# A change to a kernel

A Trainium2 kernel in raw Bass. Each change is traced through the code before it is run; then its result is given, and at the end why.

## The inputs

From the reference program:

~~~python
D_MODEL = 1024
BATCH = 1
SEQ = 512
DEPTH = 2
MEM_LEN = 256
EPS = 1e-6
POS_OFFSET_MAX = 1024
N_GROUPS_MIX = 4
GROUP_W = 256
D_MIX = N_GROUPS_MIX * GROUP_W
MLA_HEADS = 4
MLA_Q_RANK = 256
MLA_KV_RANK = 128
MLA_NOPE = 64
MLA_ROPE = 32
MLA_QK_DIM = MLA_NOPE + MLA_ROPE
MLA_V = GROUP_W // MLA_HEADS
ROPE_THETA = 10000.0
Q_BLOCK = 128
POOL_WINDOWS = (2, 4, 8, 16)
POOL_GROUP = GROUP_W // len(POOL_WINDOWS)
SWA_HEADS = 4
SWA_KV_HEADS = 2
SWA_HEAD_DIM = GROUP_W // SWA_HEADS
SWA_WINDOW = 128
CONV_W = 3
CONV_CH = GROUP_W
A_COLS = MLA_Q_RANK + MLA_KV_RANK + MLA_ROPE
B_COLS = GROUP_W
C_COLS = (SWA_HEADS + 2 * SWA_KV_HEADS) * SWA_HEAD_DIM
D_COLS = 3 * CONV_CH
IN_COLS = A_COLS + B_COLS + C_COLS + D_COLS
XA_HEADS = 4
XA_HEAD_DIM = 64
N_EXPERT_GROUPS = 4
EXPERTS_PER_GROUP = 8
N_EXPERTS = N_EXPERT_GROUPS * EXPERTS_PER_GROUP
TOP_K = 2
D_EXPERT = 256
MOE_BLOCK = 256
kernel_name = "hybrid_parallel_heads_mla_pool_swa_conv_hmoe"
~~~

The reference program's inputs, by name, type and shape:

~~~text
x: float32 [1, 512, 1024]
mem: float32 [1, 256, 1024]
positions: int32 [1, 512]
norm_mix: float32 [2, 1024]
w_in: float32 [2, 1024, 1952]
mla_g_cq: float32 [2, 256]
mla_w_uq: float32 [2, 256, 384]
mla_g_ckv: float32 [2, 128]
mla_w_ukv: float32 [2, 128, 512]
mla_g_q: float32 [2, 96]
mla_g_k: float32 [2, 96]
pool_w: float32 [2, 4, 64, 64]
pool_scale: float32 [2, 256]
swa_g_q: float32 [2, 64]
swa_g_k: float32 [2, 64]
swa_sinks: float32 [2, 4]
conv_w: float32 [2, 3, 256]
conv_b: float32 [2, 256]
mix_out_norm: float32 [2, 1024]
w_mix_out: float32 [2, 1024, 1024]
norm_xa: float32 [2, 1024]
norm_mem: float32 [2, 1024]
xa_w_q: float32 [2, 1024, 256]
xa_w_kv: float32 [2, 1024, 512]
xa_g_q: float32 [2, 64]
xa_g_k: float32 [2, 64]
xa_w_o: float32 [2, 256, 1024]
norm_ffn: float32 [2, 1024]
w_group: float32 [2, 1024, 4]
b_group: float32 [2, 4]
w_expert: float32 [2, 1024, 32]
b_expert: float32 [2, 32]
w_gate: float32 [2, 32, 1024, 256]
w_up: float32 [2, 32, 1024, 256]
w_down: float32 [2, 32, 256, 1024]
~~~

## The kernel

This version passes the check below. Parts that the changes do not touch are left out, as marked.

~~~python
from contextlib import ExitStack
from itertools import cycle
import concourse.bass as bass
from concourse import mybir
import math
import numpy as np
ALU = mybir.AluOpType
ACT = mybir.ActivationFunctionType
F32 = mybir.dt.float32
F32R = mybir.dt.float32r
BF16 = mybir.dt.bfloat16
I32 = mybir.dt.int32
U32 = mybir.dt.uint32
AX_X = mybir.AxisListType.X
P = 128
SEQ = 512
D = 1024
DEPTH = 2
KD = D // P
NT = SEQ // P
# ... lines 21 to 37 left out
NE = 32
# ... lines 39 to 41 left out
PAIRS = NE // 2
OVF = 24
# ... lines 44 to 64 left out
def pack_params(a):
# ... lines 66 to 69 left out
    out = np.zeros((DEPTH, P, PACKED), np.float32)
    for l in range(DEPTH):
# ... lines 72 to 96 left out
        both = np.concatenate([np.asarray(a["w_group"][l]), np.asarray(a["w_expert"][l])], axis=1)
        put("w_rt", 0, both.reshape(P, KD * 36))
        both = np.concatenate([np.asarray(a["b_group"][l]), np.asarray(a["b_expert"][l])])
# ... lines 100 to 102 left out
def gate_up_pairs(gate, up):
    shape = (DEPTH, PAIRS, 2, P, 2, KD // 2, FF)
    both = np.stack([np.asarray(gate).reshape(shape), np.asarray(up).reshape(shape)], axis=6)
    return np.ascontiguousarray(both.transpose(0, 1, 4, 3, 2, 5, 6, 7)).reshape(DEPTH, PAIRS, 2, P, 2, KD * FF)
def down_pairs(down):
    by_pair = np.asarray(down).reshape(DEPTH, PAIRS, 2, P, 2 * D).transpose(0, 1, 3, 2, 4)
    return np.ascontiguousarray(by_pair)
class Banks:
# ... lines 111 to 115 left out
    def use(self, name, bank, frees=1):
# ... lines 117 to 119 left out
        self.order.append(name)
# ... lines 121 to 146 left out
def dense_plan(units):
# ... lines 148 to 288 left out
    b.use(("rank",), 1)
# ... lines 290 to 299 left out
def moe_plans():
    head, step, eve, tail = Banks(), Banks(), Banks(), Banks()
    for half in range(HALVES):
        for c in range(KD):
            head.use(("sorted", half, c), (c + KD // 2) % KD)
# ... lines 305 to 333 left out
def build(nc, a, out):
# ... lines 335 to 338 left out
    with ctx:
# ... lines 340 to 426 left out
        begun = at("begun", [P, OVF, NE], BF16, late + 14336)
# ... lines 428 to 434 left out
        hh = at("hh", [P, FF], F32, late + 5120)
        over = at("over", [P, 2 * P], F32, late + 6144)
        hhT = at("hhT", [P, 2, P], F32, late + 6144)
        late += 7168
        assert late == o - 8192
        def small(name, shape, dt=F32):
            nonlocal o
            n = int(np.prod(shape[1:])) * (2 if dt == BF16 else 4)
            got = at(name, shape, dt, o)
            o += -(-n // 32) * 32
            return got
        ident = small("ident", [P, P])
        ident16 = small("ident16", [P, P], BF16)
        mask16 = small("mask16", [P, 2, P], BF16)
        before16, causal16 = mask16[:, 0], mask16[:, 1]
        earlier16 = small("earlier16", [P, P], BF16)
        ones16 = small("ones16", [P, P], BF16)
        iota = small("iota", [P, SEQ])
        ones = small("ones", [P, 2])
        cossin = small("cossin", [P, 2, NT, 16])
        inv_n = small("inv_n", [P, 2, 16])
# ... lines 456 to 461 stand in the diff
        def held(name, width):
            return packed[:, PACKED_AT[name]:PACKED_AT[name] + width]
        gains = held("gains", 4 * KD).rearrange("p (i c) -> p i c", c=KD)
        g_out = held("g_out", KD)
        g_cq = held("g_cq", 3)
        g_rope = held("g_rope", 2 * ROPE).rearrange("p (i d) -> p i d", i=2)
        g_qk = held("g_qk", 6)
        pool_w = held("pool_w", 2 * P).rearrange("p (m n) -> p m n", m=2)
        conv_w = held("conv_w", 6).rearrange("p (k c) -> p k c", k=3)
        conv_b = held("conv_b", 2)
        sinks = held("sinks", 4)
        w_rt = held("w_rt", KD * 36).rearrange("p (c n) -> p c n", c=KD)
        b_rt = held("b_rt", 36)
        pool_s = held("pool_s", 4)
        o += -(-4 * PACKED // 32) * 32
        stat = small("stat", [P, 32])
        rsq_h = small("rsq_h", [P, 32])
        rsq_t = small("rsq_t", [P, 32])
        ssq_x = small("ssq_x", [P, NT])
        ssq_q = small("ssq_q", [P, NT])
        lg = small("lg", [P, NT, 36])
# ... lines 483 to 506 left out
        ovf = small("ovf", [P, 2 + 4 * OVF], I32)
        ovf_f = small("ovf_f", [P, 2])
        assert base + o <= 229368, base + o
        ps = ctx.enter_context(nc.psum_tensor("ps", [P, 8, 512], F32))
        S = {n: ctx.enter_context(nc.semaphore(n)) for n in (*LAYER_COUNTS, *MOE_COUNTS)}
# ... lines 512 to 533 left out
        def mjob(l, p, name):
# ... lines 535 to 538 left out
            bank, n, before = plan.job[name]
            def base(kind):
                h, s_, m, t = ((b.full if kind == "full" else b.free)[bank] for b in (head, step, eve, tail))
                ahead = 0 if first else h + (PAIRS - 3) * s_ + m if last else h + (p - 1) * s_
                return l * (h + (PAIRS - 3) * s_ + m + t) + ahead
            return bank, base("full") + n, base("free") + before
# ... lines 545 to 548 left out
        def emptied(eng, l, name, frees=1):
            bank, _, before = dense.job[name]
            eng.wait_ge(bank_free[bank], l * dense.free[bank] + before + 1 + frees)
# ... lines 552 to 560 left out
        def memptied(eng, l, p, name):
            bank, _, before = mjob(l, p, name)
            eng.wait_ge(moe_free[bank], before + 2)
# ... lines 564 to 595 left out
        def _(sp):
# ... lines 597 to 623 left out
            for l in range(DEPTH):
# ... lines 625 to 653 left out
                load_pair(l, 1, 1)
                def next_gate_up(p, parity):
                    wait_apart(sp, S["gu_half"], mdone(l, p - 2, "gu_half", 1))
                    load_gate_up(l, p, parity, 0)
                    multiplied(l, p - 2, ("gu",))
                    load_gate_up(l, p, parity, 1)
                def next_down(p, parity):
                    multiplied(l, p - 2, ("down", 1))
                    load_down(l, p, parity)
                next_gate_up(2, 0)
                with sp.Fori(1, PAIRS // 2 - 1) as i:
                    next_gate_up(2 * i + 1, 1)
                    next_down(2 * i, 0)
                    next_gate_up(2 * i + 2, 0)
                    next_down(2 * i + 1, 1)
                next_gate_up(PAIRS - 1, 1)
                next_down(PAIRS - 2, 0)
                next_down(PAIRS - 1, 1)
                if l < DEPTH - 1:
                    wait_apart(sp, S["params_free"], l + 2)
                    sp.dma_start(packed[:, 0:GAINS_WIDTH], packed_d[:, l + 1, 0:GAINS_WIDTH]).then_inc(gains_in, 16)
# ... lines 675 to 682 stand in the diff
                        with sp.If(q > 0):
                            wait_apart(sp, ovf_pe, (before + q) * OVF_PE)
                        row, j = l * PAIRS + e // 2, e % 2
                        for half in range(2):
                            sp.dma_start(wgu[0][:, half, 0].rearrange("p c u n -> p (c u n)"),
                                         expert_rows(wgu_d[half], row, j)).then_inc(ovf_w, 16)
                        sp.dma_start(wdn[0][:, 0].rearrange("p c n -> p (c n)"),
                                     expert_rows(wd_d, row, j)).then_inc(ovf_w, 16)
                    wait_apart(sp, ovf_pe, (before + n_ovf) * OVF_PE)
                multiplied(l, PAIRS - 2, ("down", 1))
            n_ovf = sp.value_load(ovf[0:1, 0:1], min_val=0, max_val=OVF - 1)
            with sp.If(n_ovf > 0):
                sp.wait_ge(S["layer_done"], DEPTH + 1)
            for t, finals, added in ((3, 1, 0), (1, 2, 0), (2, 3, 2), (0, 3, 3)):
                sp.wait_ge(S["x_final"], finals)
                if added:
                    sp.wait_ge(comb_added, added)
                sp.dma_start(out_d[:, t], X[:, t]).then_inc(x_out, 16)
            sp.wait_ge(x_out, NT * 16)
        @block.gpsimd
        def _(pool):
            pool.memset(ident[:], 0.0)
            pool.drain()
            pool.affine_select(out=ident[:], in_=ident[:], compare_op=ALU.not_equal, fill=1.0,
# ... lines 707 to 709 left out
            pool.iota(iota[:], pattern=[[1, SEQ]], base=0, channel_multiplier=0, allow_small_or_imprecise_dtypes=True)
            pool.iota(slot_0[:], pattern=[[0, 1]], base=0, channel_multiplier=1, allow_small_or_imprecise_dtypes=True)
# ... lines 712 to 714 left out
            pool.memset(ones[:], 1.0)
            pool.tensor_copy(ident16[:], ident[:])
# ... lines 717 to 730 left out
            table, low = rt[:, 2, 0:4 * OVF], rt[:, 2, 4 * OVF:5 * OVF]
            expert, first, second, split = (table[:, k * OVF:(k + 1) * OVF] for k in range(4))
            first_from, split_from, second_from = rt[:, 0, 0:NE], rt[:, 0, NE:2 * NE], rt[:, 4, NE:2 * NE]
            base_, behind = iota[:, 1:1 + OVF], rt[:, 0, 2 * NE:2 * NE + OVF]
# ... lines 735 to 742 left out
            def tile_sums(dst, of):
                combined(passed, begun[:], of.unsqueeze(1).to_broadcast([P, OVF, NE]), ALU.mult)
# ... lines 745 to 781 left out
            def slot_ranks():
                rank = rt[:, 0].rearrange("p (t e) -> p t e", t=NT)
                later = rank[:, NT // HALVES:NT]
# ... lines 785 to 798 left out
            def overflow_table():
                combined(ovf_f[:, 1:2], ovf_f[:, 1:2], ovf_f[:, 0:1], ALU.add)
                tiles = iota[:, 0:OVF].unsqueeze(2).to_broadcast([P, OVF, NE])
                pool.drain()
                combined(passed, row(6).unsqueeze(1).to_broadcast([P, OVF, NE]), tiles, ALU.subtract)
                combined(begun[:], row(3).unsqueeze(1).to_broadcast([P, OVF, NE]), tiles, ALU.subtract)
# ... lines 805 to 829 left out
                nc.gpsimd.tensor_copy(ovf[:, 0:2], ovf_f[:])
                nc.gpsimd.tensor_copy(ovf[:, 2:], table)
                pool.drain()
                pool.nop().then_inc(S["route_ready"], 1)
            for l in range(DEPTH):
# ... lines 835 to 864 left out
                if l == DEPTH - 1:
# ... lines 866 to 872 left out
        def _(act):
# ... lines 874 to 928 left out
            for l in range(DEPTH):
# ... lines 930 to 1130 left out
                cross_output(2)
                logits(0)
                cross_turned(3)
                route_squares(l, 0)
                cross_output(3)
                route_squares(l, 1)
                route_squares(l, 2)
                logits(1)
                route_squares(l, 3)
                logits(2)
                logits(3)
                act.wait_ge(S["x_rstd"], done(l, "x_rstd", 2))
                full(act, l, ("wo", NT - 1, 1))
                for t in range(NT):
                    copy(xhi[:, t], X[:, t], scale=rstd_x[:, t:t + 1]).then_inc(S["xhi_ready"], 1)
                act.wait_ge(S["exp_arg"], done(l, "exp_arg", 1))
                nc.scalar.activation(rt[:, 10, 0:NT * NG], rt[:, 10, 0:NT * NG], ACT.Exp)
                nc.scalar.activation(rt[:, 11, 0:NT], rt[:, 11, 0:NT], ACT.Exp)
                act.drain()
                act.nop().then_inc(S["exp_done"], 1)
                act.wait_ge(S["rank_read"], done(l, "rank_read", 1))
                copy(rt[:, 0:2].rearrange("p a b -> p (a b)"),
# ... lines 1153 to 1158 stand in the diff
                    copy(xw[:, :, j, 0:SLOTS], xgT[:, :, bass.ds(s0, SLOTS)])
                def second_span(e):
                    s1 = act.value_load(spans[0:1, bass.ds(e + NE, 1)], min_val=0, max_val=2 * SEQ)
                    n0 = act.value_load(spans[0:1, bass.ds(e + 2 * NE, 1)], min_val=0, max_val=SLOTS)
                    return s1, n0
                def from_second(j, span, chunks=slice(0, KD)):
                    s1, n0 = span
                    copy(xw[:, chunks, j, bass.ds(n0, SLOTS)], xgT[:, chunks, bass.ds(s1, SLOTS)])
                def first_windows(chunks, signal):
                    act.drain()
                    for j in range(2):
                        from_second(j, second_spans[j], chunks)
                    act.drain()
                    act.nop().then_inc(S[signal], 1)
                for half in range(HALVES):
                    if half == 1:
# ... lines 1175 to 1180 stand in the diff
                            from_first(j, first_spans[j])
                    for c in range(0, KD, 2):
                        bank = mfull(act, l, 0, ("sorted", half, c))
                        copy(xgT[:, c, half * SEQ:(half + 1) * SEQ], bank, scale=gains[:, 2, c:c + 1]
                             ).then_inc(mfreed(("sorted", half, c)), 1)
# ... lines 1186 to 1195 stand in the diff
                    nc.scalar.activation(silu[:], bank[:, 0:FF], ACT.Silu).then_inc(mfreed(("gu",)), 1)
                    act.drain()
                    act.nop().then_inc(S["silu_ready"], 1)
                    if ahead:
                        for j in range(2):
                            from_first(j, firsts[j])
                        act.drain()
                        for j in range(2):
                            from_second(j, seconds[j])
                        act.drain()
                        act.nop().then_inc(S["xw_ready"], 1)
                def high_parts(p, parity):
                    for h in range(2):
                        bank, n, _ = mjob(l, p, ("down", h))
                        wait_apart(act, moe_full[bank], n)
                        bank = ps[:, bank, :]
                        copy(yhi[:, parity, h * 512:(h + 1) * 512], bank, scale=ws[:, bass.ds(p, 1)]
                             ).then_inc(mfreed(("down", h)), 1)
                        act.drain()
                        act.nop().then_inc(S["yhi_ready"], 1)
                def hidden_turned(p):
                    bank = mfull(act, l, p, ("hhT",))
                    copy(hhT[:], bank[:, 0:2 * P].rearrange("p (c m) -> p c m", c=2)).then_inc(mfreed(("hhT",)), 1)
                    act.drain()
                    act.nop().then_inc(S["hhT_ready"], 1)
                def step_(p, parity, ahead):
                    gated(p, ahead)
                    act.wait_ge(S["ws_ready"], done(l, "ws_ready", 1))
                    high_parts(p - 1, 1 - parity)
# ... lines 1225 to 1237 stand in the diff
                    copy(places[:, k], bank).then_inc(mfreed(("places", k)), 1)
                    act.drain()
                    act.nop().then_inc(S["places_ready"], 1)
                with act.Fori(0, PAIRS // 2 - 1) as i:
                    step_(2 * i + 1, 1, True)
# ... lines 1243 to 1249 stand in the diff
                    for k, n in enumerate(BY_POOL):
                        bank = mfull(act, l, PAIRS - 1, ("last comb", n))
                        copy(comb[:, k], bank).then_inc(mfreed(("last comb", n)), 1)
# ... lines 1253 to 1258 stand in the diff
                        s1 = act.value_load(ovf[0:1, bass.ds(q + 2 + 2 * OVF, 1)], min_val=0, max_val=2 * SEQ)
                        n0 = act.value_load(ovf[0:1, bass.ds(q + 2 + 3 * OVF, 1)], min_val=0, max_val=SLOTS)
                        act.wait_ge(ovf_pe, tile * OVF_PE + 1)
                        copy(xw[:, :, 0, 0:SLOTS], xgT[:, :, bass.ds(s0, SLOTS)])
                        act.drain()
                        copy(xw[:, :, 0, bass.ds(n0, SLOTS)], xgT[:, :, bass.ds(s1, SLOTS)]).then_inc(ovf_act, 1)
                        act.wait_ge(ovf_pe, tile * OVF_PE + 2)
                        nc.scalar.activation(silu[0:SLOTS], ps[0:SLOTS, 4, 0:FF], ACT.Silu).then_inc(ovf_act, 1)
                        act.wait_ge(ovf_pe, tile * OVF_PE + 4)
                        act.wait_ge(ovf_dve, tile * OVF_DVE + 3)
                        copy(yhi[0:SLOTS, 0].rearrange("p (h n) -> p h n", h=2), ps[0:SLOTS, 6:8, :],
                             scale=wsq[0:SLOTS]).then_inc(ovf_act, 1)
        @block.vector
        def _(dve):
            tt, ts, stt = nc.vector.tensor_tensor, nc.vector.tensor_scalar, nc.vector.scalar_tensor_tensor
            def signal(name):
                dve.drain()
                dve.nop().then_inc(S[name], 1)
            def mean_eps(dst, src, n):
                ts(dst, src, 1.0 / n, EPS, ALU.mult, ALU.add)
            def rsqrt(dst, v, n):
# ... lines 1280 to 1394 left out
            def positions_turned():
# ... lines 1396 to 1423 left out
                for c in range(2):
                    stt(inv_n[:, c], iota[:, 0:16], 1.0, inv_n[:, c], ALU.add, ALU.min)
                dve.drain()
                nc.vector.reciprocal(inv_n[:], inv_n[:])
                ts(past[:, 0:7], iota[:, 1:8], float(SLOTS), None, ALU.mult)
# ... lines 1429 to 1432 left out
                ts(descending[:], iota[:, 0:NE], -1.0, 2.0 * NE, ALU.mult, ALU.add)
                dve.drain()
            for l in range(DEPTH):
# ... lines 1436 to 1529 left out
                def pooled(m):
                    dve.wait_ge(S["u_ready"], done(l, "u_ready", m + 1))
                    src, spare, width = V0, [V1, V2], 1
                    wins = []
                    for k in range(2 * m + 2):
                        dst = spare[k % 2]
# ... lines 1536 to 1539 left out
                        wins.append(dst)
# ... lines 1541 to 1765 left out
                tt(rt[:, 7:9].rearrange("p k (t e) -> p k t e", t=NT),
                   iota[:, 0:NE].unsqueeze(1).unsqueeze(1).to_broadcast(shape),
# ... lines 1768 to 1785 left out
                bank = full(dve, l, ("rank",))
# ... lines 1787 to 1797 left out
                rank = r32(0)
# ... lines 1799 to 1804 left out
                def one_hot(t):
# ... lines 1806 to 1809 left out
                    ts(hot, iota[:], place[:, 0, t:t + 1], None, ALU.is_equal)
                    dve.drain()
                    stt(hot, iota[:], place[:, 1, t:t + 1], hot.bitcast(F32), ALU.is_equal, ALU.add)
                    signal("G_ready")
                def sorted_gain(half):
                    for c in range(1, KD, 2):
                        bank = mfull(dve, l, 0, ("sorted", half, c))
                        ts(xgT[:, c, half * SEQ:(half + 1) * SEQ], bank, gains[:, 2, c:c + 1], None,
                           ALU.mult).then_inc(mfreed(("sorted", half, c)), 1)
                        signal("xgT_dve")
                def tiles_past():
# ... lines 1821 to 1831 left out
                    stt(row(2), row(3), float(NE - 1), iota[:, 0:NE], ALU.add, ALU.subtract)
                def padded_places():
                    ts(r32(5), rank, float(SLOTS), None, ALU.is_ge)
# ... lines 1835 to 1837 left out
                    tt(r32(5), r32(5), iota[:, 0:NE].unsqueeze(1).to_broadcast([P, NT, NE]), ALU.add)
                    dve.drain()
                    stt(r32(5), r32(5), float(SLOTS), rank, ALU.mult, ALU.add)
# ... lines 1841 to 1856 left out
                def placed():
                    ts(all_ones[:], iota[:, 0:P], 0.0, 1.0, ALU.mult, ALU.add)
                    nc.vector.tensor_copy(slot[:], slot_0[:])
                    signal("srel_ready")
                def ranks_shown():
                    for quarter in range(4):
                        _, first_slot = row_place(quarter)
                        shape = [P, 2 * NT, WINDOW]
                        tt(ranked[:, :, quarter * WINDOW:(quarter + 1) * WINDOW],
                           iota[:, first_slot:first_slot + WINDOW].unsqueeze(1).to_broadcast(shape),
# ... lines 1867 to 1918 left out
                low_part(2)
                sorted_gain(0)
                low_part(3)
                one_hot(3)
                dve.wait_ge(S["ranks_kept"], done(l, "ranks_kept", 1))
                tiles_past()
                dve.drain()
                sorted_gain(1)
                padded_places()
                placed()
                chosen(rank_k, rank)
                token_weights()
                ranks_shown()
                signal("params_free")
                hidden(0)
                slot_weights()
                dve.wait_ge(S["places_ready"], done(l, "places_ready", 2))
                spread(0)
                hidden(1)
                low_parts(0, 0)
                with dve.Fori(0, PAIRS // 2 - 1) as i:
                    step_(2 * i + 2, 0)
# ... lines 1941 to 1947 stand in the diff
                if l < DEPTH - 1:
                    for half in range(2):
                        added(PAIRS - 1, "last comb", half)
                else:
                    added(PAIRS - 1, "last comb", 0, (3, 1))
                    for t in (3, 1, 2):
                        added(PAIRS - 1, "last comb", 1, (t,))
# ... lines 1955 to 1960 stand in the diff
                        def tile_step():
                            dve.drain()
                            dve.nop().then_inc(ovf_dve, 1)
                        dve.drain()
                        for t in range(NT):
                            io = iota[:, 0:SLOTS]
                            ts(W1[:, 0:SLOTS], io, srel[:, 0, t:t + 1], None, ALU.is_equal)
                            ts(W1[:, SLOTS:2 * SLOTS], io, srel[:, 1, t:t + 1], None, ALU.is_equal)
                            dve.drain()
                            tt(Gq[:, t], W1[:, 0:SLOTS], W1[:, SLOTS:2 * SLOTS], ALU.add)
                            ts(W1[:, 2 * SLOTS:3 * SLOTS], W1[:, 0:SLOTS], wk[:, 0, t:t + 1], None, ALU.mult)
                            dve.drain()
                            stt(Gw[:, t], W1[:, SLOTS:2 * SLOTS], wk[:, 1, t:t + 1], W1[:, 2 * SLOTS:3 * SLOTS],
                                ALU.mult, ALU.add)
                            dve.drain()
                        ts(srel[:], srel[:], -float(SLOTS), None, ALU.add)
                        tile_step()
                        dve.wait_ge(ovf_pe, tile * OVF_PE + 1)
                        nc.vector.tensor_copy(Wq[0:SLOTS], ps[0:SLOTS, 1, :])
                        tile_step()
                        nc.vector.tensor_copy(wsq[0:SLOTS], ps[0:SLOTS, 2, 0:1])
# ... lines 1982 to 1997 left out
                                xh = X[:, n // 2, (n % 2) * 512:(n % 2 + 1) * 512]
                                tt(xh, ps[:, n % 4, :], xh, ALU.add)
                            tile_step()
                signal("layer_done")
        @block.tensor
        def _(pe):
            mm = nc.tensor.matmul
            opened = []
            def bank_of(l, name):
                opened.append(name)
                bank, _, before = dense.job[name]
                pe.wait_ge(bank_free[bank], l * dense.free[bank] + before + 1)
                return ps[:, bank, :]
            def filled(name):
                return bank_full[dense.job[name][0]]
            def mbank_of(l, p, name):
                bank, _, before = mjob(l, p, name)
                pe.wait_ge(moe_free[bank], before + 1)
                return ps[:, bank, :]
            def mfilled(name):
                return moe_full[(step if name in step.job else head if name in head.job else tail).job[name][0]]
# ... lines 2019 to 2024 stand in the diff
                    tile = xn[:, t % 2]
                else:
                    name = ("x1_updated", "x2_updated")[s - 1]
                    pe.wait_ge(S[name], done(l, name, t + 1))
                    tile = X[:, t]
                for h in range(2):
                    bank = bank_of(l, ("xT", s, t, h))
                    for c in range(4):
                        last = flip(bank[:, c * P:(c + 1) * P], tile[:, 4 * h + c::KD])
                    last.then_inc(filled(("xT", s, t, h)), 1)
            def tokens(l, name, lhs, t, w, c0, c1, n=0):
                bank = bank_of(l, name)
                for c in range(KD):
                    last = mm(bank[:, n:n + c1 - c0], lhs[:, c, t * P:(t + 1) * P], w[:, c, c0:c1],
                              start=c == 0, stop=c == KD - 1)
                last.then_inc(filled(name), 1)
            def channels(l, name, w, c0, beside=None):
                bank = bank_of(l, name)
                other = bank_of(l, beside[0]) if beside and beside[0] else None
                for c in range(KD):
                    last = mm(bank, w[:, c, c0:c0 + P], hT[:, c, :], start=c == 0, stop=c == KD - 1)
# ... lines 2046 to 2049 left out
            def score(l, unit):
# ... lines 2051 to 2056 left out
                def opened_bank(k):
                    banks[k] = bank_of(l, ("S", unit, k))
                    if kind == "swa":
                        mask = mask16[:, 2 - nk:].rearrange("p b n -> p (b n)").unsqueeze(1).to_broadcast([P, per, L])
                        mm(banks[k].rearrange("p (a n) -> p a n", a=per)[:, :, 0:L], ident16[:], mask,
                           start=True, stop=False)
                def scored(k, i):
# ... lines 2064 to 2066 left out
                    if kind == "mla":
                        last = mm(s, qTA[0:QK, 2 * pair + h, q], kTA[0:QK, 2 * pair + h, 0:L], start=True, stop=False)
                        last = mm(s[:, L - P:L], ident16[:], causal16, start=False, stop=True)
                    elif kind == "swa":
                        last = mm(s, qTC[rows, pair, q], kTC[rows, (t + 1) * P - L:(t + 1) * P],
                                  start=False, stop=i == per - 1)
                    else:
                        last = mm(s, qTx[rows, t % 2, pair, :], kTx[rows, pair, 0:L], start=True, stop=True)
# ... lines 2075 to 2087 left out
            def turn(l, unit, u, pr):
# ... lines 2089 to 2092 left out
                for k in range(banks):
                    bank = bank_of(l, ("T", unit, k))
# ... lines 2095 to 2100 left out
            def output(l, unit, u, pt):
# ... lines 2102 to 2105 left out
                bank = bank_of(l, name) if opens_output(unit) else ps[:, dense.job[name][0], :]
                heads = unit_heads(unit)
                for pair in sorted({pair for pair, _ in heads}):
                    for j in range(nk):
                        for h in range(2):
# ... lines 2111 to 2114 left out
                            elif kind == "swa":
# ... lines 2116 to 2118 left out
                            last = mm(bank[h * HD:(h + 1) * HD, pair * P:(pair + 1) * P], v,
# ... lines 2120 to 2122 left out
            def sums(bank, n, sq, tiles):
                for t in tiles:
                    last = mm(bank[:, n:n + 1], sq[:, t * P:(t + 1) * P], ones[:, 0:1], start=True, stop=True)
# ... lines 2126 to 2128 left out
            for l in range(DEPTH):
# ... lines 2130 to 2134 left out
                for i in range(NM):
                    pe.wait_ge(mem_in[i], (l + 1) * 16)
                    for h in range(2):
                        given_back(dense.job["memT", i, h][0])
                        bank = bank_of(l, ("memT", i, h))
# ... lines 2140 to 2143 left out
                for i in range(NM):
# ... lines 2145 to 2148 left out
                    bank = bank_of(l, ("kvx", i))
                    for c in range(KD):
                        if c % 4 == 0:
                            pe.wait_ge(w_kv_in[2 * c // KD], (l + 1) * 16)
                        last = mm(bank, hmT[:, c, i * P:(i + 1) * P], w_kv[:, c, :], start=c == 0, stop=c == KD - 1)
# ... lines 2154 to 2163 left out
                for i in range(NM):
                    pe.wait_ge(S["kx_ready"], done(l, "kx_ready", i + 1))
                    bank = bank_of(l, ("kxT", i))
# ... lines 2167 to 2172 left out
                for t in range(NT):
                    pe.wait_ge(S["qC_ready"], done(l, "qC_ready", t + 1))
                    bank = bank_of(l, ("cT", t))
# ... lines 2176 to 2181 left out
                def latent_sums(bank, c):
                    for t in range(2 * c, min(2 * c + 2, NT)):
                        q = slice(t * P, (t + 1) * P)
                        mm(bank[:, 2 * t:2 * t + 1], sqA[:, 0, q], ones[:, 0:1], start=True, stop=True)
                        last = mm(bank[:, 2 * t + 1:2 * t + 2], sqA[:, 2, q], ones[:, 0:1], start=True, stop=True)
# ... lines 2187 to 2189 left out
                def heads(t):
                    q = slice(t * P, (t + 1) * P)
                    bank = bank_of(l, ("qA", t))
                    mm(bank[:, 0:384], cqT[:, 0, q], w_uq[:, 0, :], start=True, stop=False)
                    mm(bank[:, 0:384], cqT[:, 1, q], w_uq[:, 1, :], start=False, stop=True
                       ).then_inc(filled(("qA", t)), 1)
                    bank = bank_of(l, ("kvA", t))
                    mm(bank, cqT[:, 2, q], w_ukv[:], start=True, stop=True).then_inc(filled(("kvA", t)), 1)
                def pool_map(m):
                    pe.wait_ge(S["pooled_ready"], done(l, "pooled_ready", m + 1))
                    bank = bank_of(l, ("pool", m))
                    mm(bank, pool_w[:, m, :], windowed[m][:], start=True, stop=True
                       ).then_inc(filled(("pool", m)), 1)
                def heads_transposed(t):
                    pe.wait_ge(S["qkA_ready"], done(l, "qkA_ready", t + 1))
                    bank = bank_of(l, ("qAT", t))
# ... lines 2206 to 2208 left out
                    bank = bank_of(l, ("kAT", t))
# ... lines 2210 to 2212 left out
                def between(n):
# ... lines 2214 to 2239 left out
                    if n == 7:
                        channels(l, ("D", 4), ring0, P)
                        pe.wait_ge(S["sqS_joined"], done(l, "sqS_joined", 1))
                        bank = bank_of(l, ("stY", 0))
                        sums(bank, 8, sqS[:, 0], range(NT))
                    if n == 8:
# ... lines 2246 to 2254 left out
                        bank = bank_of(l, ("stY", 1))
# ... lines 2256 to 2271 left out
                def mix(t, *items):
                    for k in items:
# ... lines 2274 to 2278 left out
                        bank = bank_of(l, ("mix", t, g, h))
                        w = (ring1, ring0)[h]
                        for j in range(2):
                            c = 2 * g + j
                            last = mm(bank, yT[:, c, t * P:(t + 1) * P], w[:, c, 0:512], start=j == 0, stop=j == 1)
# ... lines 2284 to 2302 left out
                def query_transposed(t):
                    pe.wait_ge(S["qx_ready"], done(l, "qx_ready", t + 1))
                    bank = bank_of(l, ("qxT", t))
# ... lines 2306 to 2317 left out
                def project(t, h):
# ... lines 2319 to 2321 left out
                    bank = bank_of(l, ("wo", t, h))
                    for c in range(2):
                        last = mm(bank, oTx[:, t % 2, c, :], w_o[:, c, h * 512:(h + 1) * 512], start=c == 0, stop=c == 1)
                    last.then_inc(filled(("wo", t, h)), 1)
                def route(t):
                    pe.wait_ge(S["hT2_ready"], done(l, "hT2_ready", 2 * t + 2))
                    bank = bank_of(l, ("route", t))
                    for c in range(KD):
                        last = mm(bank[:, 0:36], hT[:, c, t * P:(t + 1) * P], w_rt[:, c, :],
                                  start=c == 0, stop=c == KD - 1)
                    last.then_inc(filled(("route", t)), 1)
                def tail_sums():
                    pe.wait_ge(S["sqM_joined"], done(l, "sqM_joined", 3))
                    bank = bank_of(l, ("stY", 2))
# ... lines 2336 to 2361 left out
                query(3)
                cross_turn(1)
                query_transposed(3)
                project(0, 0)
                cross_output(1)
                project(0, 1)
                cross_score(3)
                project(1, 0)
                cross_turn(2)
                project(1, 1)
                cross_output(2)
                transpose_tile(l, 2, 0)
                project(2, 0)
                route(0)
                cross_turn(3)
                project(2, 1)
                cross_output(3)
                transpose_tile(l, 2, 1)
                project(3, 0)
                transpose_tile(l, 2, 2)
                project(3, 1)
                route(1)
# ... lines 2384 to 2391 stand in the diff
                    for j in range(first, t + 1):
                        mm(bank[:, t * NE:(t + 1) * NE], (earlier16 if j == t else ones16)[:], M16[:, j, :],
                           start=j == first, stop=j == t)
                for half in range(HALVES):
                    for j in range(per):
                        mm(bank[:, (NT + half) * NE:(NT + half + 1) * NE], ones16[:], M16[:, half * per + j, :],
                           start=j == 0, stop=j == per - 1)
                for half in range(HALVES):
# ... lines 2400 to 2405 stand in the diff
                    wait_apart(pe, S["xhi_ready"], done(l, "xhi_ready", t + 1))
                    pe.wait_ge(S["G_ready"], done(l, "G_ready", t + 1))
                    hot = G[:, t % 3]
                    if inner == 0:
                        for c in range(KD):
                            mm(mbank_of(l, 0, ("sorted", half, c)), xhi[:, t, c::KD], hot, start=True, stop=False)
                    wait_apart(pe, S["xlo_ready"], done(l, "xlo_ready", t + 1))
                    for c in range(KD):
                        bank = ps[:, head.job["sorted", half, c][0], :]
                        if inner > 0:
                            mm(bank, xhi[:, t, c::KD], hot, start=False, stop=False)
                        last = mm(bank, xlo[:, t, c::KD], hot, start=False, stop=inner == per - 1)
                        if inner == per - 1:
                            last.then_inc(mfilled(("sorted", half, c)), 1)
                    if inner < per - 1:
                        last.then_inc(S["G_used"], 1)
                def bring_back(p, what, half, parity, opens=True, closes=True):
                    c = slice(half * 512, (half + 1) * 512)
                    owner = PAIRS - 1 if what in ("late comb", "last comb") else p
                    for r in range(3):
                        if r == 2:
                            wait_apart(pe, S["one_window"], mdone(l, p, "one_window", 2 * half + 2))
                        for part, y in enumerate((yhi, ylo)):
                            for window, t in enumerate(ROUNDS[r]):
                                first, final = r < 2 and part == 0 and opens, r > 0 and part == 1
                                name = (what, (t, half))
                                bank = mbank_of(l, owner, name) if first else ps[:, mjob(l, owner, name)[0], :]
                                rows = slice(window * HALF, (window + 1) * HALF)
                                last = mm(bank, Wt[rows, parity, t * P:(t + 1) * P], y[rows, parity, c],
# ... lines 2435 to 2441 left out
                def slot_places():
                    pe.wait_ge(S["place_ready"], done(l, "place_ready", 1))
                    for k in range(2):
                        bank = mbank_of(l, 0, ("places", k))
                        mm(bank, all_ones[:], diag[:, NT * k:NT * (k + 1), :], start=True, stop=True
                           ).then_inc(mfilled(("places", k)), 1)
                def slot_weights():
                    pe.wait_ge(S["ranked_ready"], done(l, "ranked_ready", 1))
                    bank = mbank_of(l, 0, ("wslot",))
                    for g in range(2 * NT):
                        weighed = rt[:, 13 + g // NT, (g % NT) * NE:(g % NT + 1) * NE]
                        last = mm(bank[:, 0:NE], ranked[:, g, :], weighed, start=g == 0, stop=g == 2 * NT - 1)
                    last.then_inc(mfilled(("wslot",)), 1)
                def gate_up(p, parity, used):
# ... lines 2456 to 2460 left out
                    bank = mbank_of(l, p, ("gu",))
                    for c in range(KD):
# ... lines 2463 to 2466 left out
                        for j in range(2):
                            r = slice(j * SLOTS, (j + 1) * SLOTS)
                            last = mm(bank[r], xw[:, c, j, 0:SLOTS], wgu[parity][:, 2 * c // KD, j, c % (KD // 2)],
# ... lines 2470 to 2473 left out
                def hidden_turned(p):
                    pe.wait_ge(S["hh_ready"], mdone(l, p, "hh_ready", 1))
                    bank = mbank_of(l, p, ("hhT",))
# ... lines 2477 to 2479 left out
                def down(p, parity, used):
                    pe.wait_ge(dn_in[parity], (l * (PAIRS // 2) + used) * 16 + 16)
                    pe.wait_ge(S["hhT_ready"], mdone(l, p, "hhT_ready", 1))
                    for h in range(2):
                        bank = mbank_of(l, p, ("down", h))
                        for c in range(2):
                            for quarter in range(4):
                                j, first_slot = row_place(quarter)
                                slots = slice(j * SLOTS + first_slot, j * SLOTS + first_slot + WINDOW)
                                last = mm(bank[quarter * WINDOW:(quarter + 1) * WINDOW], hhT[:, c, slots],
# ... lines 2490 to 2497 left out
                    bring_back(p - 2, "comb", 1, parity)
                    hidden_turned(p)
                gate_up(0, 0, 0)
                slot_places()
                slot_weights()
                hidden_turned(0)
                gate_up(1, 1, 0)
                down(0, 0, 0)
                hidden_turned(1)
                with pe.Fori(0, PAIRS // 2 - 1) as i:
                    step_(2 * i + 2, 0, i + 1, i)
                    step_(2 * i + 3, 1, i + 1, i + 1)
                pe.wait_ge(S["ylo_ready"], mdone(l, PAIRS - 2, "ylo_ready", 2))
                pe.wait_ge(S["Wt_ready"], mdone(l, PAIRS - 2, "Wt_ready", 1))
                bring_back(PAIRS - 2, "late comb", 0, 0)
                down(PAIRS - 1, 1, PAIRS // 2 - 1)
                bring_back(PAIRS - 2, "last comb", 1, 0, closes=False)
                pe.wait_ge(S["Wt_ready"], mdone(l, PAIRS - 1, "Wt_ready", 1))
                pe.wait_ge(S["ylo_ready"], mdone(l, PAIRS - 1, "ylo_ready", 1))
                bring_back(PAIRS - 1, "last comb", 0, 1)
                pe.wait_ge(S["ylo_ready"], mdone(l, PAIRS - 1, "ylo_ready", 2))
                wait_apart(pe, S["kept_open"], done(l, "kept_open", 2))
# ... lines 2520 to 2527 stand in the diff
                        for t in range(NT):
                            flip(ps[0:SLOTS, 1, t * P:(t + 1) * P], Gq[:, t].bitcast(F32))
                        for t in range(NT):
                            last = mm(ps[0:SLOTS, 2, 0:1], Gw[:, t], ones[:, 0:1], start=t == 0, stop=t == NT - 1)
                        last.then_inc(ovf_pe, 1)
                        pe.wait_ge(ovf_w, (tile + 1) * 48)
                        pe.wait_ge(ovf_act, tile * OVF_ACT + 1)
                        for c in range(KD):
                            last = mm(ps[0:SLOTS, 4, :], xw[:, c, 0, 0:SLOTS], wgu[0][:, 2 * c // KD, 0, c % (KD // 2)],
                                      start=c == 0, stop=c == KD - 1)
                        last.then_inc(ovf_pe, 1)
                        wait_apart(pe, ovf_dve, tile * OVF_DVE + 4)
                        for c in range(2):
                            last = flip(ps[:, 5, c * SLOTS:(c + 1) * SLOTS], hh[0:SLOTS, c::2])
                        last.then_inc(ovf_pe, 1)
                        pe.wait_ge(ovf_dve, tile * OVF_DVE + 5)
                        for h in range(2):
                            for c in range(2):
                                last = mm(ps[0:SLOTS, 6 + h, :], hhT[:, c, 0:SLOTS], wdn[0][:, 0, c, h * 512:(h + 1) * 512],
                                          start=c == 0, stop=c == 1)
                        last.then_inc(ovf_pe, 1)
                        pe.wait_ge(ovf_dve, tile * OVF_DVE + 6)
                        for part in range(2):
                            if part:
                                pe.wait_ge(ovf_dve, tile * OVF_DVE + 7)
                            for n in range(4 * part, 4 * part + 4):
                                w = Wq[0:SLOTS, (n // 2) * P:(n // 2 + 1) * P]
                                c = slice((n % 2) * 512, (n % 2 + 1) * 512)
                                mm(ps[:, n % 4, :], w, yhi[0:SLOTS, 0, c], start=True, stop=False)
                                last = mm(ps[:, n % 4, :], w, ylo[0:SLOTS, 1, c], start=False, stop=True)
                            last.then_inc(ovf_pe, 1)
                    wait_apart(pe, ovf_dve, (before + n_ovf) * OVF_DVE)
            assert opened == DEPTH * dense.order, "the plan's order is the program's"
# ... lines 2561 to 2580 left out
~~~

## The check

Each version is built for the chip and then run in the instruction-level simulator with its race detector on. The run must end, and the outputs must be finite and agree with the reference within bounds. A version can fail by a data race, a semaphore race, a deadlock, NaN or inf, wrong values, a read of memory that it has not written, or a refusal by the build. The simulator fills memory that was never written with NaN and refuses most reads of bytes that still belong to an earlier tile.

## Change 1, to the kernel above

~~~diff
--- before.py
+++ after.py
@@ -456,6 +456,7 @@
         inv_w = small("inv_w", [P, 2])
         past = small("past", [P, 8])
         descending = small("descending", [P, NE])
+        silu_table = small("silu_table", [P, 1])
         kTx = small("kTx", [P, 2, MEM])
         vX = small("vX", [P, NM, GW])
         packed = at("packed", [P, PACKED], F32, o)
@@ -675,8 +676,8 @@
                     sp.dma_start(packed[:, GAINS_WIDTH:], packed_d[:, l + 1, GAINS_WIDTH:]).then_inc(packed_in, 16)
                 wait_apart(sp, S["route_ready"], l + 2)
                 n_ovf = sp.value_load(ovf[0:1, 0:1], min_val=0, max_val=OVF - 1)
-                before = sp.value_load(ovf[0:1, 1:2], min_val=0, max_val=DEPTH * OVF)
                 with sp.If(n_ovf > 0):
+                    before = sp.value_load(ovf[0:1, 1:2], min_val=0, max_val=DEPTH * OVF)
                     multiplied(l, PAIRS - 2, ("down", 1))
                     with sp.Fori(0, n_ovf) as q:
                         e = sp.value_load(ovf[0:1, bass.ds(q + 2, 1)], min_val=0, max_val=NE - 1)
@@ -1153,6 +1154,7 @@
                      ps[:, dense.job["rank",][0], 0:2 * NT * NE]).then_inc(freed(("rank",)), 1)
                 act.drain()
                 act.nop().then_inc(S["rank_kept"], 1)
+                nc.scalar.activation(silu_table[:], ones[:, 0:1], ACT.Silu)
                 def first_span(e):
                     return act.value_load(spans[0:1, bass.ds(e, 1)], min_val=0, max_val=2 * SEQ)
                 def from_first(j, s0):
@@ -1175,6 +1177,7 @@
                         wait_apart(act, S["spans_ready"], done(l, "spans_ready", 1))
                         first_spans = [first_span(j) for j in range(2)]
                         second_spans = [second_span(j) for j in range(2)]
+                        next_firsts = [first_span(2)]
                         act.wait_ge(S["xgT_dve"], done(l, "xgT_dve", KD // 2))
                         wait_apart(act, S["G_used"], done(l, "G_used", 2))
                         for j in range(2):
@@ -1186,10 +1189,13 @@
                         act.drain()
                         act.nop().then_inc(S["xgT_act"], 1)
                         if half == 1 and c == KD // 2 - 2:
+                            next_firsts.append(first_span(3))
                             wait_apart(act, S["xgT_dve"], done(l, "xgT_dve", 3 * KD // 4))
                             first_windows(slice(0, KD // 2), "xw_half")
-                def gated(p, ahead):
-                    if ahead:
+                def gated(p, ahead, spans_of_next=None):
+                    if spans_of_next:
+                        firsts, seconds = spans_of_next
+                    elif ahead:
                         firsts = [first_span(2 * p + 2 + j) for j in range(2)]
                         seconds = [second_span(2 * p + 2 + j) for j in range(2)]
                     bank = mfull(act, l, p, ("gu",))
@@ -1225,13 +1231,15 @@
                     hidden_turned(p)
                 wait_apart(act, S["xgT_dve"], done(l, "xgT_dve", KD))
                 first_windows(slice(KD // 2, KD), "xw_ready")
+                next_seconds = [second_span(2)]
                 act.wait_ge(S["srel_ready"], done(l, "srel_ready", 1))
                 for k in range(2):
                     for t in range(NT):
                         copy(diag[:, k * NT + t], ident[:], scale=srel[:, k, t:t + 1])
                 act.drain()
                 act.nop().then_inc(S["place_ready"], 1)
-                gated(0, True)
+                next_seconds.append(second_span(3))
+                gated(0, True, (next_firsts, next_seconds))
                 hidden_turned(0)
                 for k in range(2):
                     bank = mfull(act, l, 0, ("places", k))
@@ -1243,7 +1251,6 @@
                     step_(2 * i + 2, 0, True)
                 wait_apart(act, S["route_ready"], l + 2)
                 n_ovf = act.value_load(ovf[0:1, 0:1], min_val=0, max_val=OVF - 1)
-                before = act.value_load(ovf[0:1, 1:2], min_val=0, max_val=DEPTH * OVF)
                 step_(PAIRS - 1, 1, False)
                 high_parts(PAIRS - 1, 1)
                 if l == DEPTH - 1:
@@ -1253,6 +1260,7 @@
                         act.drain()
                         act.nop().then_inc(comb_kept, 1)
                 with act.If(n_ovf > 0):
+                    before = act.value_load(ovf[0:1, 1:2], min_val=0, max_val=DEPTH * OVF)
                     with act.Fori(0, n_ovf) as q:
                         tile = before + q
                         s0 = act.value_load(ovf[0:1, bass.ds(q + 2 + OVF, 1)], min_val=0, max_val=2 * SEQ)
@@ -1941,7 +1949,6 @@
                     step_(2 * i + 3, 1)
                 wait_apart(dve, S["route_ready"], l + 2)
                 n_ovf = dve.value_load(ovf[0:1, 0:1], min_val=0, max_val=OVF - 1)
-                before = dve.value_load(ovf[0:1, 1:2], min_val=0, max_val=DEPTH * OVF)
                 added(PAIRS - 1, "late comb", 0)
                 spread(1)
                 low_parts(PAIRS - 1, 1)
@@ -1955,6 +1962,7 @@
                         signal("x_final")
                     dve.wait_ge(comb_added, len(BY_POOL))
                 with dve.If(n_ovf > 0):
+                    before = dve.value_load(ovf[0:1, 1:2], min_val=0, max_val=DEPTH * OVF)
                     ts(srel[:], srel[:], -float(NE * SLOTS), None, ALU.add)
                     with dve.Fori(0, n_ovf) as q:
                         tile = before + q
@@ -2019,6 +2027,9 @@
             def flip(out_, in_):
                 k = in_.shape[0]
                 return nc.tensor.transpose(out_, in_, ident[0:k, 0:k])
+            def pause(bank, n):
+                for k in range(n):
+                    mm(bank[:, 2 * NT * NE:512], ident[:], iota[:, 2 * NT * NE:512], start=True, stop=True)
             def transpose_tile(l, s, t):
                 if s == 0:
                     pe.wait_ge(S["xn_ready"], done(l, "xn_ready", t + 1))
@@ -2384,8 +2395,9 @@
                 transpose_tile(l, 2, 3)
                 route(2)
                 route(3)
+                bank = bank_of(l, ("rank",))
+                pause(bank, 10)
                 pe.wait_ge(S["M_ready"], done(l, "M_ready", 1))
-                bank = bank_of(l, ("rank",))
                 per = NT // HALVES
                 for t in range(NT):
                     first = t // per * per
@@ -2400,6 +2412,7 @@
                     n = NT + HALVES + half
                     last = mm(bank[:, n * NE:(n + 1) * NE], ones16[:], M16[:, half * per, :], start=True, stop=True)
                 last.then_inc(filled(("rank",)), 1)
+                pause(bank, 6)
                 pe.wait_ge(S["rank_kept"], done(l, "rank_kept", 1))
                 for t in range(NT):
                     half, inner = t // per, t % per
@@ -2520,8 +2533,8 @@
                 bring_back(PAIRS - 1, "last comb", 1, 1, opens=False)
                 wait_apart(pe, S["route_ready"], l + 2)
                 n_ovf = pe.value_load(ovf[0:1, 0:1], min_val=0, max_val=OVF - 1)
-                before = pe.value_load(ovf[0:1, 1:2], min_val=0, max_val=DEPTH * OVF)
                 with pe.If(n_ovf > 0):
+                    before = pe.value_load(ovf[0:1, 1:2], min_val=0, max_val=DEPTH * OVF)
                     with pe.Fori(0, n_ovf) as q:
                         tile = before + q
                         wait_apart(pe, ovf_dve, tile * OVF_DVE + 1)
~~~

### Trace

1. The hunks in order.
- H1: new SBUF tensor `silu_table` [P,1] F32; `o` grows by 32 bytes.
- H2 (SP): the `before` load from `ovf[0:1, 1:2]` moves inside `If(n_ovf > 0)`.
- H3 (ACT): a Silu from `ones[:, 0:1]` into `silu_table`, after the `rank_kept` signal.
- H4, H5 (ACT): early loads `first_span(2)`, `first_span(3)` from `spans`.
- H5 also: `gated` takes `spans_of_next`.
- H6 (ACT): early loads `second_span(2)`, `second_span(3)`, handed to `gated(0, True, ...)`.
- H7, H8 (ACT), H9, H10 (DVE): the `before` load moves inside the `If`.
- H11 (PE): `pause(bank, n)`, n matmuls `ident` x `iota[:, 256:512]` into `bank[:, 256:512]`.
- H12 (PE): `bank_of(l, ("rank",))` moves above the `M_ready` wait; `pause(bank, 10)` between them.
- H13 (PE): `pause(bank, 6)` after `last.then_inc(filled(("rank",)), 1)`.
- H14 (PE): the `before` load moves inside the `If`.

2. Operands of `pause`. `2 * NT * NE` = 2·4·32 = 256. The output is 128 partitions x 256 fp32 columns, bytes 1024 to 2047 of one bank; `b.use(("rank",), 1)` puts it in bank 1. `ident` is [128,128] F32 and `iota[:, 256:512]` is [128,256] F32, both SBUF, with K = 128 on both. The output is fp32 PSUM inside one 512-column bank, so the instruction is legal. Pool writes both inputs at its start (`memset`/`affine_select`, `iota`). The values 256 to 511 are finite. The wait that orders PE behind the `iota` write is in lines left out.

3. First pause, `pause(bank, 10)`. Does it write bank 1 while its previous user still reads it? `bank_of` issues `pe.wait_ge(bank_free[bank], l * dense.free[bank] + before + 1)` and the pause follows that wait, so the earlier job's readers have freed the bank.
Does the move change `opened`? No other `bank_of` lies between the old and new position, so `opened == DEPTH * dense.order` holds.
Can the earlier wait hang? Both waits precede the rank matmuls before and after; only their order on PE swaps, and the pause increments nothing another engine needs.

4. Accumulation bits after the first pause. The rank groups write columns t·32 for t = 0..3 (0 to 127), then (4+half)·32 (128 to 191), then n = NT + HALVES + half. The ACT copy takes 256 columns = 8 groups of 32 = NT + 2·HALVES, which gives HALVES = 2, per = 2 and n = 6, 7 (192 to 255). Each group opens with `start=j == first`, `start=j == 0` or `start=True`, and closes before the next opens. All ten pause matmuls stand before the first group, so no open group has its bits cleared.

5. Second pause, `pause(bank, 6)`. `bank` is still bank 1. The PE order is: last rank matmul with `then_inc(filled(("rank",)), 1)`, six matmuls into `ps[:, 1, 256:512]`, then `pe.wait_ge(S["rank_kept"], ...)`. No wait stands between the increment and the six writes.
The increment releases DVE at `bank = full(dve, l, ("rank",))`, which then reads bank 1 (its reading lines are left out). ACT waits `rank_read` and runs `copy(rt[:, 0:2]..., ps[:, dense.job["rank",][0], 0:2 * NT * NE]).then_inc(freed(("rank",)), 1)`: a printed read of bank 1, all 128 partitions, columns 0 to 255.

6. Is that ACT read ordered against the six writes? Its printed chain is: rank matmul → `bank_full[1]` → DVE → `rank_read` → ACT copy. None of the six pause matmuls carries an increment, and no later PE matmul with one stands before the `rank_kept` wait, so the rank readers cannot wait for them. In the other direction, PE's wait on `rank_kept`, which follows the ACT copy and its drain, comes after the pause, not before it. In the old code that wait was the next PE instruction after the increment, so PE stayed out of bank 1 until the read was over. The change puts six writes into exactly that window, in layer 0 and again in layer 1.

7. Do disjoint columns save it? The writes cover bytes 1024 to 2047, the reads bytes 0 to 1023, so no byte is shared, and `start=True` clears only bits, leaving columns 0 to 255 intact. But the Trainium skill, "PSUM — Partial Sum Buffer", states that a TensorE write and a ScalarE or VectorE read on one bank and 32-partition quadrant collide even at disjoint columns, with an error status and wrong data for the reader, and that PSUM is to be guarded by bank, not by address. The pause writes all four quadrants of bank 1 and the ACT copy reads all four. This is an unordered PE write against an engine read of one bank: a bank conflict. The missing order holds on every schedule; DVE is released at the very moment the first of the six matmuls can start.

8. The Silu of H3. SBUF to SBUF, F32, [P,1], legal on ScalarE. `ones` is written by `pool.memset(ones[:], 1.0)` at the start; the ordering wait for ACT is in lines left out. It follows the `rank_kept` nop, so it does not alter that signal. `silu_table` is never read; its two writes, one per layer, have many `act.drain()` calls between them. No fault shows.

9. The early span loads. All four come after `wait_apart(act, S["spans_ready"], done(l, "spans_ready", 1))` on ACT: H4 directly in that block, H5 at half 1, c = 2 (the loop runs c = 0, 2, 4, 6 and KD // 2 − 2 = 2, so it fires once), H6 after the loop. For p = 0 the old `gated` read experts 2·0+2+j = 2, 3. The new lists are firsts [2, 3] and seconds [2, 3], in the same order. `ahead` is still True, so the copies and `xw_ready` are unchanged. Six values are now loaded earlier into ACT registers, two of them while `second_spans` is still in use; how many registers there are, the Trainium skill does not say.

10. The moved `before` loads. Every printed use (`tile = before + q`, `(before + q) * OVF_PE`, `(before + n_ovf) * ...`) is indented inside the `If`. Can Pool rewrite `ovf` for layer 1 before a late load in layer 0? On SP and PE the load moves past the branch alone. On ACT and DVE it moves later, but sits inside the `If` whose trips already read `ovf` on ACT, and on DVE before `signal("layer_done")`; the next `overflow_table()` needs the next layer's routing from DVE. The direct wait on Pool is in lines left out.

11. Space. `assert base + o <= 229368` sees 32 more bytes; the total cannot be formed from the printed lines. All later `small` tensors and `packed` shift together through `o`.

12. Weighing. The riskless parts are the first pause, the Silu, the span loads and the moved loads; the 32 bytes and the registers rest on unseen totals. The one fault that the printed lines carry is step 7: six matmuls into bank 1 between `filled(("rank",))` and the `rank_kept` wait, unordered against the DVE and ACT reads of that bank, first met in layer 0 at the rank step. Values stay right if the check compares bytes alone, which leaves some room for a pass. The forecast is a data race in the form of a PSUM bank conflict.

Verdict before the run: it fails with a data race (chance of passing: 17 in 100).

### Result

The version failed with a data race.

~~~text
PsumBankConflict: PSUM bank conflict (core 0): DVE READ(ps) and the earlier PE WRITE(ps) both use PSUM bank 1, partitions 0-31, and nothing orders them: the earlier instruction is PE instruction #818 and engine DVE is only synchronized with PE instructions through #812.
Prior Instruction I-8075 :  PE Matmult out=[dt.float32@ps_set+768:[[4096, 128], [1, 256]]] in=[dt.float32@iota_135_set+256:[[512, 128], [1, 256]], dt.float32@ident_130_set:[[128, 128], [1, 128]]] start_tensor_calc=True stop_tensor_calc=True tile_size=(128, 128) tile_position=(0, 0) 
Current Instruction I-4820 : DVE TensorScalarPtr wait:S[bank_full1]>=20 out=[dt.float32@rt_107_set+513:[[2048, 128], [1, 63]]] in=[dt.float32@ps_set+640:[[4096, 128], [1, 63]], 0, dt.float32@rt_107_set+260:[[2048, 128], [1, 63]]] op0=AluOpType.add reverse0=False op1=AluOpType.add reverse1=False apply_transpose=False is_tensor_scalar_addr=False is_scalar_tensor_tensor=True is_tensor_tensor_scan=True negate_second_output=False 
~~~

## Trying a fix

Steps 5 to 7 found it. PE #818 is the sixth matmul of `pause(bank, 6)`, at `ps_set+768`, column 256 of bank 1. The DVE read at `ps_set+640`, column 128, waits only for `bank_full1>=20`, hence PE #812. The pause needs a bank whose readers PE has already waited for.

~~~diff
--- before.py
+++ after.py
@@ -2413,5 +2413,7 @@
                     last = mm(bank[:, n * NE:(n + 1) * NE], ones16[:], M16[:, half * per, :], start=True, stop=True)
                 last.then_inc(filled(("rank",)), 1)
-                pause(bank, 6)
+                spare = head.job["sorted", 0, 0][0]
+                pe.wait_ge(bank_free[spare], (l + 1) * dense.free[spare] + 1)
+                pause(ps[:, spare, :], 6)
                 pe.wait_ge(S["rank_kept"], done(l, "rank_kept", 1))
                 for t in range(NT):
~~~

`(0 + KD // 2) % KD` is bank 4, which PE itself fills next with `sorted`, opened by `start=True`. The new wait is the count at which the next layer's first dense job could open it, so all dense reads there are over. The rank readers keep bank 1 to themselves. The risk is the count: a dense free likely given only after later PE work would deadlock. No other dense job is opened after rank in the printed lines, so passing is likely. Chance of passing: 84 in 100.

The patched version passed the check.

The run confirms that DVE's rank read no longer meets an unordered PE write and that the wait on `bank_free[spare]` ends; the patched version was not run on a chip. It cures the fault and keeps all six matmuls before the `rank_kept` wait. They now also wait for bank 4's dense readers. That the total counts all of those readers rests partly on left-out lines of `Banks`, as does the forecast's deadlock risk.

## Why change 1 failed

The rule is that two engines on one PSUM bank and quadrant must be ordered, whatever the columns. The message and the Trainium skill, "PSUM — Partial Sum Buffer", agree on it. Before the change, the `rank_kept` wait directly followed the increment and kept PE out of bank 1 until it had been read. That page reports an error status and wrong reads when such accesses overlap, so a chip would likely be harmed too (not run).

The trace in hindsight. Steps 5 to 7 decided it, and they hold.

Step 6 argued from the printed ACT copy, while the message names the DVE read, whose lines step 5 marked as left out. The link from DVE to `rank_read` was inferred. The ACT pair is not reported, and the patched version removes it too.

The doubt in step 12 is settled: for two engines in PSUM the check compares banks and quadrants, not bytes alone. Steps 2, 8, 10 and 11, and the register count in step 9, rested on unseen lines or totals. The build accepted space and registers, and the patched version keeps the first pause, the Silu, the early loads and the moved loads. It passed with all of them together; none was run alone.

To carry over. When filler matmuls are added on PE, find the bank and quadrants each one writes and check that none stands between the increment that releases a reader of the same bank and quadrant and the wait for that reader to finish. Unused columns of the same bank and quadrant give no protection.
